# A change to a kernel

A Trainium2 kernel in raw Bass. Each change is traced through the code before it is run; then its result is given, and at the end why.

## The inputs

From the reference program:

~~~python
D_MODEL = 1024
BATCH = 1
SEQ = 512
DEPTH = 1
DEC_BATCH = 1
DEC_SEQ = 64
PAST_LEN = 256
CHUNK = 64
Q_BLOCK = 128
A_QK_DIM = 64
A_V_DIM = 2 * A_QK_DIM
A_HEADS = D_MODEL // 256
A_WIDTH = A_HEADS * A_V_DIM
B_DIM = 64
B_HEADS = D_MODEL // 128
B_WIDTH = B_HEADS * B_DIM
MIX_WIDTH = A_WIDTH + B_WIDTH
IN_SPLITS = [A_WIDTH, 2 * A_WIDTH, 3 * A_WIDTH, 3 * A_WIDTH + B_WIDTH, 3 * A_WIDTH + 2 * B_WIDTH]
IN_COLS = 3 * A_WIDTH + 3 * B_WIDTH
N_EXPERTS = 64
TOP_K = 6
N_GROUPS = 8
TOPK_GROUPS = 4
EXPERTS_PER_GROUP = N_EXPERTS // N_GROUPS
D_EXPERT = D_MODEL // 4
D_SHARED = D_MODEL // 4
ROUTED_SCALE = 2.5
EPS = 1e-6
NEG_INF = -1e30
kernel_name = "hymba_diffattn_stickbreak_moe_adaln_stream_step"
_drawn_inputs = setup_inputs
def setup_inputs(seed: int = 0) -> dict:
    key = jax.random.key(seed)
    ks = jax.random.split(key, 26)
    f32 = jnp.float32
    nrm = lambda k, shape, s: jax.random.normal(k, shape, f32) * s
    d = D_MODEL
    return {
        'x_prompt': nrm(ks[0], (BATCH, SEQ, d), 1.0),
        'x_sample': nrm(ks[1], (DEC_BATCH, DEC_SEQ, d), 1.0),
        'cache_a_k': nrm(ks[2], (DEPTH, DEC_BATCH, PAST_LEN, A_HEADS, 2 * A_QK_DIM), 1.0),
        'cache_a_v': nrm(ks[3], (DEPTH, DEC_BATCH, PAST_LEN, A_HEADS, A_V_DIM), 1.0),
        'cache_b_k': nrm(ks[4], (DEPTH, DEC_BATCH, PAST_LEN, B_HEADS, B_DIM), 1.0),
        'cache_b_v': nrm(ks[5], (DEPTH, DEC_BATCH, PAST_LEN, B_HEADS, B_DIM), 1.0),
        'c_prompt': nrm(ks[6], (BATCH, d), 1.0),
        'c_sample': nrm(ks[7], (DEC_BATCH, d), 1.0),
        'w_ada': nrm(ks[8], (DEPTH, d, 6 * d), 0.5 * d ** -0.5),
        'b_ada': nrm(ks[9], (DEPTH, 6 * d), 0.02),
        'w_in': nrm(ks[10], (DEPTH, d, IN_COLS), d ** -0.5),
        'lam_params': nrm(ks[11], (DEPTH, 4, A_QK_DIM), 0.1),
        'g_sub_a': 1.0 + nrm(ks[12], (DEPTH, A_V_DIM), 0.02),
        'g_sub_b': 1.0 + nrm(ks[13], (DEPTH, B_DIM), 0.02),
        'w_out': nrm(ks[14], (DEPTH, MIX_WIDTH, d), MIX_WIDTH ** -0.5),
        'w_router': nrm(ks[15], (DEPTH, d, N_EXPERTS), d ** -0.5),
        'b_router': nrm(ks[16], (DEPTH, N_EXPERTS), 0.01),
        'w_gate': nrm(ks[17], (DEPTH, N_EXPERTS, d, D_EXPERT), d ** -0.5),
        'w_up': nrm(ks[18], (DEPTH, N_EXPERTS, d, D_EXPERT), d ** -0.5),
        'w_down': nrm(ks[19], (DEPTH, N_EXPERTS, D_EXPERT, d), D_EXPERT ** -0.5),
        'w_shared_gate': nrm(ks[20], (DEPTH, d, D_SHARED), d ** -0.5),
        'w_shared_up': nrm(ks[21], (DEPTH, d, D_SHARED), d ** -0.5),
        'w_shared_down': nrm(ks[22], (DEPTH, D_SHARED, d), D_SHARED ** -0.5),
        'g_final': 1.0 + nrm(ks[23], (d,), 0.02),
    }
def setup_inputs(seed=0):
    import zlib
    import numpy as np
    out = dict(_drawn_inputs(seed))
    spreads = {}
    factors = {'cache_b_k': 3.176, 'g_sub_a': 4.39, 'g_sub_b': 3.524, 'g_final': 2.908}
    for name, (base, spread) in spreads.items():
        noise = np.random.default_rng([zlib.crc32(name.encode()), seed]).standard_normal(out[name].shape)
        drawn = base * np.exp(spread * noise) if base else spread * noise
        out[name] = __import__('jax').numpy.asarray(drawn.astype(out[name].dtype))
    for name, factor in factors.items():
        out[name] = (out[name] * factor).astype(out[name].dtype)
    return out
~~~

## The kernel

This version passes the check below. Parts that the changes do not touch are left out, as marked.

~~~python
from contextlib import ExitStack
import concourse.bass as bass
from concourse import mybir
F32 = mybir.dt.float32
I32 = mybir.dt.int32
U32 = mybir.dt.uint32
ALU = mybir.AluOpType
ACT = mybir.ActivationFunctionType
AX = mybir.AxisListType.X
P = 128
D = 1024
KC = D // P
TP, TS = 512, 64
T = TP + TS
TH = T // 2
NT = TP // P + 1
ROWS = [P, P, P, P, TS]
PAST = 256
PT = PAST // P
HA, HB = 4, 8
DB = 64
NE, NG, EG = 64, 8, 8
TOPK, TOPG = 6, 4
FE = 256
EPS = 1e-6
BIG = 1e30
LAM0 = 0.8 - 0.6
ADA_FIRST = 4
SLOT = 64
# ... lines 30 to 36 stand in the diff
          g_final, y_prompt, y_sample, ak_p, av_p, bk_p, bv_p, ak_s, av_s, bk_s, bv_s):
    ctx = ExitStack()
    with ctx:
        sem = lambda name: ctx.enter_context(nc.semaphore(name))
        N_ARENA = 53000
        arena = ctx.enter_context(nc.sbuf_tensor("arena", [P, N_ARENA], F32))
        bank = [ctx.enter_context(nc.psum_tensor(f"bank{i}", [P, 512], F32)) for i in range(8)]
# ... lines 44 to 48 left out
        def at(base, *shape, dt=F32):
            n = 1
            for s in shape:
                n *= s
            v = arena[:, base:base + n]
            if dt != F32:
                v = v.bitcast(dt)
            if len(shape) == 2:
                v = v.rearrange("p (a b) -> p a b", b=shape[1])
            elif len(shape) == 3:
                v = v.rearrange("p (a b c) -> p a b c", b=shape[1], c=shape[2])
            return v
        G_OUT = 6 + 12 - ADA_FIRST
        a_x = take(NT * D)
        a_h = take(NT * D)
        a_ring = take(3 * 4096)
        a_att = take(KC * T * 2 + KC * PAST + NT * D + PT * D)
        a_tmp = take(7168)
        X = at(a_x, NT, D)
        HT = at(a_h, KC, T)
        OA = at(a_h, NT, D)
        RING = [at(a_ring + 4096 * i, KC, 512) for i in range(3)]
        QT = at(a_att, KC, T)
        OT = QT
        a_kt = a_att + KC * T
        KT = at(a_kt, KC, T)
        a_ckt = a_kt + KC * T
        CKT = at(a_ckt, KC, PAST)
        a_v = a_ckt + KC * PAST
        V = at(a_v, NT, D)
        XN = V
        TC = [at(a_v + 4 * TH * i, 4, TH) for i in range(4)]
        SB = [at(a_ckt, 4, 256), at(a_ckt + 1024, 4, 256), at(a_v + NT * D, 4, 256)]
        UB = [at(a_tmp + 3584 + TH * c, TH) for c in range(2)]
        WB = [at(a_tmp + 3584 + TH * (2 + c), TH) for c in range(2)]
        QK = [(QT, 0, -DB ** -0.5), (KT, 0, 1.0), (QT, 4, DB ** -0.5), (KT, 4, 1.0)]
        CV = at(a_v + NT * D, PT, D)
        BIAS = at(a_tmp, HA, 512)
        KO = [at(a_tmp + o, 512) for o in (2048, 2560, 3072, 5632, 6144, 6656)]
        CK = at(a_tmp + 3584, PT, D)
        a_keep = take(1536)
        SE = [at(a_tmp + 3584, 2, 512), at(a_tmp + 4608, 2, 512), at(a_keep, 2, 512)]
        JUNK = SE[2].rearrange("p a b -> p (a b)")
        WT = at(a_tmp + 5632, 2, 512)
        LK = at(a_tmp, 2, 1536)
        LS = [at(a_tmp + 6144 + 384 * i, 3, P) for i in range(2)]
        AT = at(a_tmp + 3072, 2, 1536)
        H2S = at(a_tmp, NT, D)
        SA = at(a_keep, 2, T)
        r_free = (G_OUT + 2) % 3
        r_late = [i for i in range(3) if i != r_free]
        NS = 5
        DN = [at(a_att + 4096 + 2048 * i, 2, D) for i in (3, 0, 1, 2)] + [at(a_tmp + 5120, 2, D)]
        gu_base = [a_ring + 4096 * r_late[0], a_att, a_ring + 4096 * r_late[1], a_ring + 4096 * r_free, a_h]
# ... lines 103 to 109 stand in the diff
        HGS = at(a_tmp + 2560, 512)
        SI = at(a_tmp + 4224, P)
# ... lines 112 to 118 stand in the diff
        NONES = at(take(P), P)
        UP = at(take(P), P)
        ONES = at(take(P), P)
        SMT = at(take(66), 66)
# ... lines 123 to 128 left out
        ADA_AT = [a_att + FIRST * i for i in range(5)] + [a_v + NT * D, a_tmp + FIRST, a_tmp + 2 * FIRST]
        ADA = [at(b, FIRST) for b in ADA_AT]
        MOD = at(take(96), 48, 2)
# ... lines 132 to 148 left out
        START = at(take(NE + 2), NE + 2, dt=I32)
        W6 = at(take(NT * YK), NT, YK)
        LPX = at(a_keep + 1024, 256)
        LPM = at(a_keep + 1280, 128)
        r0 = [a_att + 4096 + 4 * 2048]
        def rt(*shape, dt=F32):
# ... lines 155 to 160 left out
        SC = rt(NT, NE)
# ... lines 162 to 173 left out
        M = rt(NT, NE)
        LT = at(a_tmp + 6144, 256)
        MS = at(a_tmp + 5120, NT + 1, NE)
        COMB = rt(NT, NE)
        DEN = rt(NT)
        RDEN = rt(NT)
# ... lines 180 to 186 left out
        SL = rt(NT, NE)
        S8 = rt(NT, 8)
# ... lines 189 to 193 left out
        RECI = rt(NT, 8, dt=I32)
        RECF = rt(NT, 8)
        ITEMS = rt(IC)
        PLACES = rt(SLOT)
# ... lines 198 to 214 stand in the diff
        small_ld, x_ld, lam_ld, router_ld, ck_ld, cv_ld, sh_ld = map(sem, ("small_ld", "x_ld", "lam_ld", "router_ld", "ck_ld", "cv_ld", "sh_ld"))
        ring_ld = [sem(f"ring_ld{i}") for i in range(3)]
        ada_ld = [sem(f"ada_ld{i}") for i in range(KC)]
        ht_act, ht_dve = sem("ht_act"), sem("ht_dve")
# ... lines 219 to 223 left out
        sq_done, ms_ready, rs_ready, xn_ready = map(sem, ("sq_done", "ms_ready", "rs_ready", "xn_ready"))
# ... lines 225 to 238 left out
        sg_done, sg_silu, as_ready, sd_done = map(sem, ("sg_done", "sg_silu", "as_ready", "sd_done"))
        mask_ready, pos_done, start_ready, sidx_ready, rec_ready, ohi_ready, ohi_rest, ohp_ready, oh_done, idx_ready = map(
            sem, ("mask_ready", "pos_done", "start_ready", "sidx_ready", "rec_ready", "ohi_ready", "ohi_rest", "ohp_ready", "oh_done", "idx_ready"))
        g2_mm, g2_ready = sem("g2_mm"), sem("g2_ready")
        exp_ld = [sem(f"exp_ld{i}") for i in range(NS)]
        gathered = [sem(f"gathered{i}") for i in range(2)]
        scattered = [sem(f"scattered{i}") for i in range(2)]
        cur_tok, cur_row, hgt_done, hgt_ready, gu_done, silu_done, ac_ready, at_done, ae_ready, dn_done, yo_ready, \
            hg_staged = map(sem, ("cur_tok", "cur_row", "hgt_done", "hgt_ready", "gu_done", "silu_done", "ac_ready", "at_done",
                                  "ae_ready", "dn_done", "yo_ready", "hg_staged"))
        gf_ld, yb_first, w6_ready, acc_ready, y_ready, y_stored, fin_x, init_ready, sc_clear, diag_ready = map(
# ... lines 250 to 255 stand in the diff
        ada_v, in_v, out_v = kp(w_ada[0]), kp(w_in[0]), kp(w_out[0])
        cols = lambda v, n: v[:, :, 512 * n:512 * n + 512]
        G_IN = 0
        SEQ = (0, 1, 3, 4, 2, 5)
# ... lines 260 to 280 left out
        ZS = [(0, 512), (512, 384), (896, 384)]
        def zbank(h, j):
            b = 3 * (h % 2) + min(j, 2)
            o = 256 if j == 3 else 0
# ... lines 285 to 291 stand in the diff
            return v[:, 0:4, HA + h] if h < HB else v[0:TS, 4, HA:HA + HB]
        @block.sync
        def _(sp):
            sp.dma_start(SMALL[0:8, :], c_prompt.rearrange("b (k p) -> (b k) p", p=P)).then_inc(small_ld, 16)
# ... lines 296 to 303 left out
            for k in range(KC):
                sp.dma_start(ADA[k], ada_v[:, k, 0:FIRST]).then_inc(ada_ld[k], 16)
            for g, parts in enumerate(groups):
                if g == G_IN + 3:
                    sp.wait_ge(ada_done, ADA_FIRST)
                    sp.dma_start(WR, kp(w_router[0])).then_inc(router_ld, 16)
                    sp.dma_start(BR, b_router.to_broadcast([P, NE])).then_inc(router_ld, 16)
                if g == G_ADA:
# ... lines 312 to 314 left out
                    sp.dma_start(CK[:, :, 512:D], cache_b_k[0, 0].rearrange("(j p) h d -> p j (h d)", p=P)).then_inc(ck_ld, 16)
                    sp.dma_start(CV[:, :, 0:512], cache_a_v[0, 0].rearrange("(j p) h d -> p j (h d)", p=P)).then_inc(cv_ld, 16)
                    sp.dma_start(CV[:, :, 512:D], cache_b_v[0, 0].rearrange("(j p) h d -> p j (h d)", p=P)).then_inc(cv_ld, 16)
# ... lines 318 to 321 left out
                if g == 0:
                    for k in range(0, KC, 2):
                        sp.dma_start(RING[0][:, k:k + 2, :], in_v[:, k:k + 2, 0:512]).then_inc(in0_ld[k // 2], 16)
                    continue
                for view, a, b in parts:
                    sp.dma_start(RING[g % 3][:, :, a:b], view).then_inc(ring_ld[g % 3], 16)
# ... lines 328 to 330 left out
            def load_down(e, j):
                sp.dma_start(DN[j], w_down[0, bass.ds(e, 1)].rearrange("e (f p) n -> p (e f) n", p=P)).then_inc(exp_ld[j], 16)
            sp.wait_ge(*used(G_OUT - 1))
            sp.dma_start(WSG[:, :, 0:FE], kp(w_sg[0])).then_inc(sh_ld, 16)
            sp.dma_start(WSG[:, :, FE:2 * FE], kp(w_su[0])).then_inc(sh_ld, 16)
# ... lines 336 to 342 left out
            sp.wait_ge(start_ready, 1)
            load_down(4, 4)
            sp.wait_ge(exp_ld[4], 16)
# ... lines 346 to 351 stand in the diff
                    sp.wait_ge(dn_done, first + 1)
                    load_down(e + (NS - 1), (j + NS - 1) % NS)
                first = sp.value_load(START[0:1, bass.ds(e + 1, 1)], min_val=1, max_val=NI)
                sp.wait_ge(gu_done, first)
                load_wide(e + NS, j)
            for j in range(NS):
                refill(j, j, j > 0)
            with sp.Fori(0, (NE - NS) // NS - 1) as g:
                for j in range(NS):
                    refill(g * NS + (j + NS), j, True)
            for e in range((NE - NS) // NS * NS, NE - NS):
                refill(e, e % NS, True)
# ... lines 364 to 372 stand in the diff
            sp.wait_ge(scattered[1], (pairs + 1) * 16)
            sp.wait_ge(gathered[0], (pairs + 2) * 16)
# ... lines 375 to 384 stand in the diff
                dst = y_prompt[0, t * P:t * P + P, :] if t < 4 else y_sample[0]
                sp.dma_start(dst, X[0:r, t, :]).then_inc(y_stored, 16)
            sp.wait_ge(y_stored, 16 * NT)
        @block.gpsimd
        def _(pool):
            n = [0]
            def chain(ins):
                n[0] += 1
                ins.then_inc(pool_s, 1)
                pool.wait_ge(pool_s, n[0])
            pool.memset(IDENT, 0.0)
# ... lines 396 to 400 left out
            pool.affine_select(out=IDENT, in_=IDENT, compare_op=ALU.not_equal, fill=1.0, base=0, pattern=[[-1, P]], channel_multiplier=1)
# ... lines 402 to 410 left out
            for a, (kp_o, ks_o) in enumerate(((ak_p, ak_s), (bk_p, bk_s))):
                for t in range(NT):
# ... lines 413 to 415 left out
                    pool.dma_start(dst.rearrange("s h d -> s (h d)"), KO[u % 6][0:ROWS[t], :]).then_inc(ko_stored[u % 6], 16)
# ... lines 417 to 421 left out
            def later_logs(h):
# ... lines 423 to 431 left out
                pool.tensor_tensor(ls[:, 0, :], lk[:, ZO[2] + P:ZO[2] + 2 * P], lk[:, ZO[3]:ZO[3] + P], ALU.add).then_inc(ls_ready, 1)
# ... lines 433 to 435 left out
                pool.tensor_tensor(ls[:, 2, :], lk[:, ZO[1] + 2 * P:ZO[1] + 3 * P], ls[:, 0, :], ALU.add).then_inc(ls_ready, 1)
# ... lines 437 to 476 left out
            for t in (0, 2):
                if t:
                    pool.wait_ge(oh_done, TOPK * (t - 1))
                for k in range(TOPK):
                    pool.tensor_scalar(OHI[0][:, k, :], ITEMS, COLF[:, t, k:k + 1], None, ALU.is_equal).then_inc(ohi_ready, 1)
# ... lines 482 to 488 left out
            def gather(i, x, column):
                pool.tensor_copy(ICUR[:, x:x + 1], column).then_inc(cur_tok, 1)
                pool.wait_ge(cur_tok, i + 1)
                pool.sem_inc(pool_mark)
                pool.indirect_dma_start(HG[x], None, h2_halves, bass.IndirectOffsetOnAxis(ap=ICUR[:, x:x + 1], axis=0),
                                        bounds_check=2 * T - 1, oob_is_err=False).then_inc(gathered[x], 16)
            def scatter(i, x):
                pool.tensor_copy(ICUR[:, 2 + x:3 + x], IDX[:, 1, bass.ds(i, 1)]).then_inc(cur_row, 1)
                pool.wait_ge(cur_row, i + 1)
                pool.sem_inc(pool_mark)
                pool.indirect_dma_start(y_halves, bass.IndirectOffsetOnAxis(ap=ICUR[:, 2 + x:3 + x], axis=0), YO[x], None,
                                        bounds_check=2 * T * YK - 1, oob_is_err=False).then_inc(scattered[x], 16)
            gather(0, 0, IDX[:, 0, 1:2])
            gather(1, 1, IDX[:, 0, 2:3])
            pool.wait_ge(yo_ready, 1)
            for x in range(2):
                pool.indirect_dma_start(y_halves, bass.IndirectOffsetOnAxis(ap=IDX[:, 1, 0:1], axis=0), YO[x], None,
                                        bounds_check=2 * T * YK - 1, oob_is_err=False).then_inc(scattered[x], 16)
            pool.wait_ge(hg_staged, 1)
            gather(2, 0, IDX[:, 0, 3:4])
            with pool.Fori(0, pairs) as g:
                for x in range(2):
                    i = g * 2 + x
                    pool.wait_ge(hg_staged, i + 2)
                    pool.sem_inc(pool_mark)
                    gather(i + 3, 1 - x, IDX[:, 0, bass.ds(i + 4, 1)])
                    pool.wait_ge(yo_ready, i + 2)
                    pool.sem_inc(pool_mark)
                    scatter(i, x)
            pool.wait_ge(yo_ready, pairs * 2 + 2)
            pool.sem_inc(pool_mark)
# ... lines 520 to 529 left out
        def _(pe):
# ... lines 531 to 569 left out
            def ada_first(k):
                pe.wait_ge(ada_ld[k], 16)
# ... lines 572 to 600 left out
            pe.transpose(bank[7][:, 0:66], SMALL[0:66, :], IDENT[0:66, 0:66]).then_inc(small_t, 1)
# ... lines 602 to 762 left out
            def b_scores(h):
# ... lines 764 to 767 left out
                for j in ((2, 3, 1, 0) if h < HB else (2, 1, 0)):
# ... lines 769 to 775 left out
                    else:
                        r = P if j < PT else TS
                        unread(j)
                        for x, g in enumerate((0, 2, 4, 6, 1, 3, 5, 7)):
# ... lines 780 to 783 left out
                            k = CKT[o:o + DB, 4 + g // 2, j * P:j * P + P] if j < PT else KT[o:o + DB, 4 + g // 2, TP:T]
                            last = pe.matmul(bank[3 * (h % 2) + j][0:r, g * TS:g * TS + TS], k, QT[o:o + DB, 4 + g // 2, TP:T],
                                             start=(g == 0), stop=True, skip_group_check=True)
                        last.then_inc(z_done, 1)
            def b_sums(h):
                for j in ((3, 2, 1, 0) if h < HB else (2, 1, 0)):
# ... lines 790 to 802 left out
                    else:
                        r = P if j < PT else TS
                        out = bank[3 * (h % 2) + j][0:r, :]
                        last = pe.matmul(out, NTRI[0:r, 0:r], LK[0:r, h % 2, j * 512:j * 512 + 512], start=False, stop=True, skip_group_check=True)
                        for l in range(j + 1, 3):
                            rl = P if l < PT else TS
                            last = pe.matmul(out, NONES[0:rl, 0:r], LK[0:rl, h % 2, l * 512:l * 512 + 512], start=False, stop=True, skip_group_check=True)
# ... lines 810 to 816 stand in the diff
                    pe.wait_ge(ob_evac, h)
                else:
                    pe.wait_ge(proj_dve, NT)
# ... lines 820 to 859 left out
            on_rows(16, 0, 5, 6).then_inc(g1_mm, 1)
# ... lines 861 to 865 left out
            on_rows(16, 1, 7, 4).then_inc(g1_mm, 1)
# ... lines 867 to 908 left out
            def shared_in(m):
                wide(WSG, HT, m, *SGB[m]).then_inc(sg_done, 1)
            pe.wait_ge(sh_ld, 32)
# ... lines 912 to 918 left out
            for u in range(NT * TOPK):
                t, k = divmod(u, TOPK)
                if t in (0, 2):
                    pe.wait_ge(ohi_ready, t // 2 * TOPK + k + 1)
# ... lines 923 to 943 left out
            def down(j):
                for f in range(2):
                    for n in range(2):
                        last = pe.matmul(bank[3][n * SLOT:n * SLOT + SLOT, :], AE[:, f, :], DN[j][:, f, 512 * n:512 * n + 512], start=(f == 0), stop=(f == 1))
                last.then_inc(dn_done, 1)
            def turn_out():
                pe.transpose(bank[2][:, 0:P], AC, IDENT).then_inc(at_done, 1)
            def item(i, j, before, ahead=None):
                pe.wait_ge(hgt_ready, i + 1)
                pe.wait_ge(ac_ready, i + 1)
                gate_up(j)
                after = pe.value_load(START[0:1, bass.ds(ahead, 1)], min_val=1, max_val=NI) if ahead is not None else None
                turn_out()
                pe.wait_ge(hg_staged, i + 2)
                pe.sem_inc(pe_mark)
                turn_in()
                pe.wait_ge(ae_ready, i + 1)
                pe.wait_ge(yo_ready, i + 1)
                pe.sem_inc(pe_mark)
                down(before)
                return after
# ... lines 965 to 968 left out
            def experts(e, count, turns):
                lo = pe.value_load(START[0:1, bass.ds(e, 1)], min_val=0, max_val=NI - 1)
                hi = pe.value_load(START[0:1, bass.ds(e + 1, 1)], min_val=1, max_val=NI)
                for j in range(count):
                    pe.wait_ge(exp_ld[j], (turns + 1) * 48)
                    pe.sem_inc(pe_mark)
                    after = item(lo, j, (j + NS - 1) % NS, e + (j + 2) if j < count - 1 else None)
                    with pe.If_lt(pe.to_reg(lo + 1), pe.to_reg(hi)):
# ... lines 977 to 983 stand in the diff
            pe.wait_ge(ac_ready, items + 1)
            turn_out()
# ... lines 986 to 1015 stand in the diff
                routed_out(t)
        @block.scalar
        def _(act):
            n = [0]
            def chain(ins):
                n[0] += 1
                ins.then_inc(act_s, 1)
                act.wait_ge(act_s, n[0])
            def squares(t, junk, done, before):
                r = ROWS[t]
                act.wait_ge(done, before)
                act.activation(junk[0:r, :], X[0:r, t, :], ACT.Square, accum_out=SS[0:r, t:t + 1]).then_inc(done, 1)
            def turned(r, dst, scale, shift, ks=range(1, KC, 2)):
                for k in ks:
                    act.wait_ge(tr_done, 9 * r + k + 1)
                    if scale:
                        ins = act.activation(dst[:, k, 0:TP], bank[k % 4][:, :], ACT.Identity, scale=scale(k), bias=shift(k) if shift else 0.0)
                    else:
                        ins = act.copy(dst[:, k, 0:TP], bank[k % 4][:, :])
# ... lines 1035 to 1039 left out
            for t in range(NT):
                squares(t, JUNK, sq_done, t)
# ... lines 1042 to 1047 left out
            for k in range(1, KC, 2):
                for s, c in ((0, slice(0, TP)), (1, slice(TP, T))):
                    ins = act.activation(HT[:, k, c], HT[:, k, c], ACT.Identity, scale=MOD[:, 8 + k, s:s + 1], bias=MOD[:, k, s:s + 1])
                ins.then_inc(ht_act, 1)
            def keys_out(q):
                act.wait_ge(kb_done, q + 1)
                b = bank[5 + q % 2]
                if q < 2 * NT:
# ... lines 1056 to 1058 left out
                    act.copy(KO[q % 6][0:r, :], b[0:r, :]).then_inc(kb_evac, 1)
                else:
                    j, a = divmod(q - 2 * NT, 2)
                    act.copy(CKT[:, 4 * a:4 * a + 4, j * P:j * P + P], b.rearrange("p (m c) -> p m c", c=P)).then_inc(kb_evac, 1)
            for i, (dst, m, s) in enumerate(QK):
                for c in range(2):
# ... lines 1065 to 1067 left out
                    act.activation(UB[c], bank[c][:, 0:TH], ACT.Copy, scale=s).then_inc(st_act, 1)
                for c in range(2):
                    act.wait_ge(st_pe, 14 * i + 3 + c)
                    act.activation(dst[:, m + c, 0:TH], bank[c][:, 0:TH], ACT.Copy, scale=s).then_inc(st_act, 1)
# ... lines 1072 to 1084 left out
            def a_exp(u):
                i, h = UNITS[u]
                r = ROWS[i]
                for m in range(2):
                    act.wait_ge(sa_read, 2 * u + m + 1)
                    s = SE[u % 3][0:r, m, 0:KEYS[i]]
                    act.activation(s, s, ACT.Exp, scale=-1.0, bias=MINS[0:r, u % 3, m:m + 1], accum_out=SUMS[0:r, i, h, m:m + 1]).then_inc(ea_done, 1)
            def a_turned(u):
# ... lines 1093 to 1100 left out
                if i < 4:
                    act.copy(WT[:, u % 2, 0:KEYS[i]], b[:, 0:KEYS[i]]).then_inc(wta_evac, 1)
# ... lines 1103 to 1107 left out
            def a_out(u):
# ... lines 1109 to 1114 left out
                act.copy(a_home(i, h), bank[6][0:r, 0:P]).then_inc(oa_evac, 1)
# ... lines 1116 to 1126 left out
            def b_fade(h):
                for x, s in enumerate((2, 1, 0)):
# ... lines 1129 to 1131 left out
                    act.activation(v, v, ACT.Exp, scale=-1.0).then_inc(fade_ready, 1)
# ... lines 1133 to 1145 left out
            def b_out(h):
                act.wait_ge(pvb_done, h + 1)
                if h < HB:
                    act.copy(OA[:, 0:4, 512 + h * DB:512 + h * DB + DB], bank[7][:, 0:4 * DB].rearrange("p (t d) -> p t d", d=DB)).then_inc(ob_evac, 1)
                else:
                    act.copy(OA[0:TS, 4, 512:768], bank[7][0:TS, 0:256])
                    act.copy(OA[0:TS, 4, 768:D], bank[7][TS:P, 0:256]).then_inc(ob_evac, 1)
# ... lines 1153 to 1181 left out
            act.copy(LT, bank[5][:, 0:256]).then_inc(lt_evac, 1)
# ... lines 1183 to 1189 left out
            act.activation(SC[:, 0:4, :].rearrange("p (h j) e -> p j h e", j=2), bank[5][:, 0:4 * NE].rearrange("p (j h e) -> p j h e", h=2, e=NE), ACT.Sigmoid)
            act.wait_ge(logit_done, 2)
            act.activation(SC[0:TS, 4, :], bank[4][0:TS, 0:NE], ACT.Sigmoid).then_inc(sc_ready, 1)
            for t in range(NT):
                r = ROWS[t]
                b = 0 if t % 2 == 0 else 6
                act.wait_ge(h2t_done, t + 1)
                rows = H2S[0:r, t, :].rearrange("p (k q) -> p k q", q=P)
                act.copy(rows[:, :, 0:64], bank[b][0:r, :].rearrange("p (q k) -> p k q", k=KC))
                act.copy(rows[:, :, 64:P], bank[b + 1][0:r, :].rearrange("p (q k) -> p k q", k=KC)).then_inc(h2_evac, 1)
                act.wait_ge(h2_evac, t + 1)
                act.dma_start(h2_rows[t * P:t * P + r, :], H2S[0:r, t, :]).then_inc(h2_stored, 16)
            for m in range(2):
                act.wait_ge(sg_done, m + 1)
                for x in range(2):
                    ins = act.activation(SA[:, m, x * TH:x * TH + TH], bank[SGB[m][x]][:, 0:TH], ACT.Silu)
                ins.then_inc(sg_silu, 1)
            act.wait_ge(h2_stored, 16 * NT)
            act.activation(AC, IDENT, ACT.Copy, scale=0.0).then_inc(ac_ready, 1)
            act.wait_ge(start_ready, 1)
            pairs = act.value_load(START[0:1, NE + 1:NE + 2], min_val=1, max_val=NI // 2)
            def stage(i, x, count):
                act.wait_ge(gathered[x], count)
                act.copy(HGS, HG[x]).then_inc(hg_staged, 1)
# ... lines 1214 to 1216 left out
            with act.Fori(0, pairs) as g:
                act.activation(CT[:, 0, 2:3], CT[:, 0, 3:4], ACT.Silu)
                for x in range(2):
                    i = g * 2 + x
                    act.wait_ge(at_done, i + 1)
                    act.copy(AE.rearrange("p f s -> p (f s)"), bank[2][:, 0:P]).then_inc(ae_ready, 1)
                    act.wait_ge(gu_done, i + 1)
                    act.activation(SI, bank[0][:, 0:P], ACT.Silu).then_inc(silu_done, 1)
                    act.wait_ge(hgt_done, i + 2)
# ... lines 1226 to 1236 stand in the diff
            act.wait_ge(gu_done, pairs * 2)
            act.wait_ge(w6_ready, 1)
# ... lines 1239 to 1252 stand in the diff
            for t in range(NT):
                if t + 2 < NT:
# ... lines 1255 to 1261 stand in the diff
            def chain(ins):
                n[0] += 1
                ins.then_inc(dve_s, 1)
                dve.wait_ge(dve_s, n[0])
            def mod_later():
                dve.wait_ge(mod_mm, 12)
                for a, b in ((ADA_FIRST, 8), (8, 10), (10, 12)):
                    ins = dve.scalar_tensor_tensor(out=MOD[:, 4 * a:4 * b, :], in0=bank[6][:, 8 * (a - ADA_FIRST):8 * (b - ADA_FIRST)].rearrange("p (c s) -> p c s", s=2),
                                                   scalar=float(a == 8), in1=SMT[:, 16 + 4 * a:16 + 4 * b].unsqueeze(2).to_broadcast([P, 4 * (b - a), 2]),
                                                   op0=ALU.add, op1=ALU.add)
                ins.then_inc(mod_ready, ADA_LATER)
            def mod_first():
                dve.wait_ge(mod_mm, ADA_FIRST)
                for x in range(2):
                    ins = dve.scalar_tensor_tensor(out=MOD[:, 8 * x:8 * x + 8, :], in0=bank[6][:, 16 * x:16 * x + 16].rearrange("p (c s) -> p c s", s=2),
                                                   scalar=float(x), in1=SMT[:, 16 + 8 * x:24 + 8 * x].unsqueeze(2).to_broadcast([P, 8, 2]),
                                                   op0=ALU.add, op1=ALU.add)
                ins.then_inc(mod_ready, ADA_FIRST)
            def means(t0, t1):
                dve.tensor_scalar(SS[:, t0:t1], SS[:, t0:t1], 1.0 / D, EPS, ALU.mult, ALU.add).then_inc(ms_ready, 1)
            def norm(t):
                r = ROWS[t]
                dve.tensor_scalar(XN[0:r, t, :], X[0:r, t, :], RS[0:r, t:t + 1], None, ALU.mult).then_inc(xn_ready, 1)
            def turned(r, dst, scale, shift, ks=range(0, KC, 2)):
                for k in ks:
                    dve.wait_ge(tr_done, 9 * r + k + 1)
                    if shift:
                        dve.tensor_scalar(dst[:, k, 0:TP], bank[k % 4][:, :], scale(k, 0), shift(k, 0), ALU.mult, ALU.add).then_inc(tr_dve, 1)
                    elif scale:
                        dve.tensor_scalar(dst[:, k, 0:TP], bank[k % 4][:, :], scale(k, 0), None, ALU.mult).then_inc(tr_dve, 1)
                    else:
                        dve.tensor_copy(dst[:, k, 0:TP], bank[k % 4][:, :]).then_inc(tr_dve, 1)
# ... lines 1294 to 1296 left out
                if not scale:
                    dve.tensor_copy(dst[:, :, TP:T], bank[4][:, :].rearrange("p (k s) -> p k s", s=TS)).then_inc(tr_dve, 1)
# ... lines 1299 to 1316 left out
            dve.tensor_reduce(LAM[0:1, :], lm, AX, ALU.add).then_inc(lam_sum, 1)
# ... lines 1318 to 1328 left out
            dve.wait_ge(sq_done, NT)
# ... lines 1330 to 1374 left out
            def added(out, src, s, to):
                dve.scalar_tensor_tensor(out=out, in0=bank[src][:, 0:TH], scalar=s, in1=to, op0=ALU.mult, op1=ALU.add).then_inc(st_dve, 1)
# ... lines 1377 to 1404 left out
            def a_read(u):
# ... lines 1406 to 1410 left out
                for m in range(2):
                    dve.tensor_tensor_reduce(SE[u % 3][0:r, m, 0:k], BIAS[0:r, h, BOFF[i]:BOFF[i] + k], bank[2 * (u % 2) + m][0:r, 0:k], 1.0, 3e38,
                                             ALU.add, ALU.min, MINS[0:r, u % 3, m:m + 1]).then_inc(sa_read, 1)
            def a_weights(u):
# ... lines 1415 to 1420 left out
                dve.scalar_tensor_tensor(out=SE[u % 3][0:r, 1, 0:k], in0=SE[u % 3][0:r, 1, 0:k], scalar=co, in1=SE[u % 3][0:r, 0, 0:k],
                                         op0=ALU.mult, op1=ALU.add).then_inc(wa_ready, 1)
# ... lines 1423 to 1458 left out
            def a_mean():
# ... lines 1460 to 1463 left out
                dve.tensor_scalar(OS[:, :, 0:HA], OS[:, :, 0:HA], 1.0 / P, None, ALU.mult).then_inc(osa_ready, 1)
            def a_norm(t):
# ... lines 1466 to 1469 left out
                dve.tensor_tensor(a, o, OR[0:r, t, 0:HA].unsqueeze(2).to_broadcast([r, HA, P]), ALU.mult).then_inc(on_ready, 1)
            def b_heads(h):
                return OA[:, 0:4, 512 + h * DB:512 + h * DB + DB] if h < HB else OA[0:TS, 4, 512:D].rearrange("p (h d) -> p h d", d=DB)
            def b_mean(h):
# ... lines 1474 to 1478 left out
                dve.tensor_scalar(m, m, 1.0 / DB, EPS, ALU.mult, ALU.add).then_inc(osb_ready, 1)
            def b_norm(h):
                dve.wait_ge(orb_ready, h + 1)
                o = b_heads(h)
                dve.tensor_tensor(o, o, b_stat(OR, h).unsqueeze(2).to_broadcast([P, 4, DB] if h < HB else [TS, HB, DB]), ALU.mult).then_inc(on_ready, 1)
# ... lines 1484 to 1520 left out
            for t in range(NT):
# ... lines 1522 to 1532 left out
                dve.tensor_tensor(X[0:r, t, :], X[0:r, t, :], XN[0:r, t, :], ALU.add).then_inc(x1_ready, 1)
                if t == 4:
                    turned(2, HT, scale2, shift2, (4, 6))
                dve.wait_ge(sq_done, NT + t + 1)
# ... lines 1537 to 1548 left out
            dve.memset(SC, 0.5).then_inc(sc_clear, 1)
# ... lines 1550 to 1593 left out
            chain(dve.tensor_tensor_scan(INC, NB, ZE, 0.0, ALU.add, ALU.add))
            chain(dve.tensor_tensor(STF[:, 0:NE], INC, NB, ALU.subtract))
            chain(dve.tensor_scalar(NB_I[:, 0:1], INC[:, NE - 1:NE], 1.0, None, ALU.add))
            dve.tensor_scalar(START[:, NE:NE + 1], NB_I[:, 0:1], 1, 1, ALU.logical_shift_right, ALU.logical_shift_left)
            dve.tensor_scalar(START[:, NE + 1:NE + 2], NB_I[:, 0:1], 1, None, ALU.logical_shift_right)
            dve.tensor_copy(START[:, 0:NE], STF[:, 0:NE]).then_inc(start_ready, 1)
            chain(dve.tensor_scalar(SBE, STF[:, 0:NE], float(SLOT), float(SLOT + 1), ALU.mult, ALU.add))
            chain(dve.tensor_tensor(SL, bank[6][:, 0:NT * NE].rearrange("p (t e) -> p t e", e=NE), SBE.unsqueeze(1).to_broadcast([P, NT, NE]), ALU.add))
            chain(dve.tensor_tensor(SL, SL, M, ALU.mult))
            for t in range(NT):
                last = dve.max(S8[:, t, :], SL[:, t, :])
            chain(last)
            chain(dve.tensor_scalar(SIDX, S8, 1.0, None, ALU.subtract))
# ... lines 1607 to 1612 left out
            for t in range(NT):
                if t >= 2:
                    dve.wait_ge(oh_done, TOPK * (t - 1))
                if t not in (0, 2):
                    dve.tensor_tensor(OHI[t % 2], ITEMS.unsqueeze(1).to_broadcast([P, TOPK, IC]), COLF[:, t, 0:TOPK].unsqueeze(2).to_broadcast([P, TOPK, IC]),
                                      ALU.is_equal).then_inc(ohi_rest, 1)
                each = [P, TOPK, SLOT]
                chain(dve.tensor_tensor(OHP[t % 2], PLACES.unsqueeze(1).to_broadcast(each), PLF[:, t, 0:TOPK].unsqueeze(2).to_broadcast(each), ALU.is_equal))
                dve.tensor_tensor(OHP[t % 2], OHP[t % 2], RECF[:, t, 0:TOPK].unsqueeze(2).to_broadcast(each), ALU.mult).then_inc(ohp_ready, 1)
            dve.wait_ge(h2_stored, 16 * NT)
            dve.memset(YO[0], 0.0)
            dve.memset(YO[1], 0.0).then_inc(yo_ready, 1)
            dve.wait_ge(oh_done, NT * TOPK)
            dve.tensor_scalar(IDX[0:SLOT, 1, :], bank[7][0:SLOT, 0:IC], float(NONE), None, ALU.add)
# ... lines 1627 to 1632 stand in the diff
            for f in range(2):
                dve.wait_ge(sg_silu, f + 1)
                dve.wait_ge(sg_done, 3 + f)
                for x in range(2):
                    a = SA[:, f, x * TH:x * TH + TH]
                    ins = dve.tensor_tensor(a, a, bank[SGB[2 + f][x]][:, 0:TH], ALU.mult)
            ins.then_inc(as_ready, 1)
            pairs = dve.value_load(START[0:1, NE + 1:NE + 2], min_val=1, max_val=NI // 2)
            def out_rows(i, x, count):
                dve.wait_ge(dn_done, i + 1)
                dve.wait_ge(scattered[x], count)
                dve.tensor_copy(YO[x], bank[3][:, :]).then_inc(yo_ready, 1)
            with dve.Fori(0, pairs) as g:
                for x in range(2):
                    i = g * 2 + x
                    dve.wait_ge(hgt_done, i + 2)
                    dve.tensor_copy(hgt, bank[1][:, :]).then_inc(hgt_ready, 1)
                    dve.wait_ge(silu_done, i + 1)
                    dve.wait_ge(at_done, i + 1)
# ... lines 1652 to 1669 stand in the diff
                dve.tensor_scalar(SS[:, t:t + 1], SS[:, t:t + 1], 1.0 / D, EPS, ALU.mult, ALU.add).then_inc(ms_ready, 1)
                dve.wait_ge(rs_ready, 2 + NT + t)
# ... lines 1672 to 1681 stand in the diff
                    a = acc[:, 512 * n:512 * n + 512]
                    ins = dve.tensor_tensor(a, a, sd_out(t, n), ALU.add)
# ... lines 1684 to 1690 stand in the diff
                if t == 0:
                    dve.wait_ge(gf_ld, 16)
                else:
                    finish(t - 1)
# ... lines 1695 to 1698 left out
_OUTS = [(1, TP, D), (1, TS, D), (1, 1, TP, HA, P), (1, 1, TP, HA, P), (1, 1, TP, HB, DB), (1, 1, TP, HB, DB),
         (1, 1, TS, HA, P), (1, 1, TS, HA, P), (1, 1, TS, HB, DB), (1, 1, TS, HB, DB)]
def kernel(**inputs):
# ... lines 1702 to 1706 left out
    for name in _INS:
        a = np.ascontiguousarray(inputs[name])
        arrays[f"in_{name}"] = a
        args.append(nc.dram_tensor(f"in_{name}", a.shape, F32, kind="ExternalInput").ap())
    for i, shape in enumerate(_OUTS):
        args.append(nc.dram_tensor(f"out_{i}", shape, F32, kind="ExternalOutput").ap())
# ... lines 1713 to 1715 left out
~~~

## The check

Each version is built for the chip and then run in the instruction-level simulator with its race detector on. The run must end, and the outputs must be finite and agree with the reference within bounds. A version can fail by a data race, a semaphore race, a deadlock, NaN or inf, wrong values, a read of memory that it has not written, or a refusal by the build. The simulator fills memory that was never written with NaN and refuses most reads of bytes that still belong to an earlier tile.

## Change 1, to the kernel above

~~~diff
--- before.py
+++ after.py
@@ -30,7 +30,7 @@
 NI = NE + T * TOPK // SLOT
 IC = NI + 4
 YK = 8
-YP = 4
+ON_PE = [(5, 4, 3, 2), (5, 4, 3, 2), (5, 4, 3), (5, 4, 3), (5, 4, 3, 2)]
 NONE = 1 << 14
 def build(nc, x_prompt, x_sample, cache_a_k, cache_a_v, cache_b_k, cache_b_v, c_prompt, c_sample, w_ada, b_ada,
           w_in, lam_params, g_sub_a, g_sub_b, w_out, w_router, b_router, w_gate, w_up, w_down, w_sg, w_su, w_sd,
@@ -103,7 +103,7 @@
         GUE = [at(b, 2, KC, FE) for b in gu_base]
         GE = [w[:, 0, :, :] for w in GUE]
         UE = [w[:, 1, :, :] for w in GUE]
-        WSG, WSD = RING[r_free], DN[0]
+        WSG = RING[r_free]
         HG = [at(a_tmp + 512 * i, 512) for i in range(2)]
         YO = [at(a_tmp + 1024 + 512 * i, 512) for i in range(2)]
         HGT = at(a_tmp + 2048, 4, 2, SLOT)
@@ -112,7 +112,7 @@
         AC = at(a_tmp + 4352, P)
         AE = at(a_tmp + 4480, 2, SLOT)
         G1 = at(a_tmp + 5120, 2, D)
-        G2 = at(a_tmp + 5120, 2, D)
+        G2 = [at(a_h + 4096, D), at(a_tmp + 6144, D)]
         GF = at(a_tmp + 3200, D)
         IDENT = at(take(P), P)
         NTRI = at(take(P), P)
@@ -198,17 +198,16 @@
         oh_base = r0[0]
         OHI = [rt(TOPK, IC) for _ in range(2)]
         OHP = [rt(TOPK, SLOT) for _ in range(2)]
+        WSD = at(oh_base, 2, D)
         EJ = at(a_tmp + 4736, TOPK, NE)
-        DIAG = at(a_tmp + 2048, 2, YP, P)
-        YB = [[(0, at(a_ring, TOPK, D))],
-              [(0, at(a_ring + 6144, TOPK, D))],
-              [(0, at(a_att, TOPK, D))],
-              [(0, at(a_att + 6144, 4, D)), (4, at(a_tmp, 2, D))],
-              [(0, at(a_h, 5, D)), (5, at(oh_base, 1, D))]]
+        DIAG = at(a_tmp + 2048, 2, 4, P)
+        FREED = {5: 4, 4: 0, 3: 1, 2: 2, 1: 3}
+        YW = {k: at(gu_base[j], 4, D) for k, j in FREED.items()}
+        YW[0] = at(a_att + 4096, 4, 2 * D)[:, :, D:2 * D]
+        YS = {k: DN[j][0:TS, 0, :] for k, j in FREED.items()}
+        YS[0] = at(a_tmp, D)[0:TS]
         def y_row(t, k):
-            for first, part in YB[t]:
-                if first <= k < first + part.shape[1]:
-                    return part[0:ROWS[t], k - first, :]
+            return YW[k][:, t, :] if t < 4 else YS[k]
         h2_rows = nc.dram_tensor("h2_rows", (T, D), F32, kind="Internal").ap()
         y_rows = nc.dram_tensor("y_rows", (T * YK, D), F32, kind="Internal").ap()
         pe_mark, pool_mark = sem("pe_mark"), sem("pool_mark")
@@ -250,6 +249,8 @@
             sem, ("gf_ld", "yb_first", "w6_ready", "acc_ready", "y_ready", "y_stored", "fin_x",
                   "init_ready", "sc_clear", "diag_ready"))
         yb_ld = [sem(f"yb_ld{i}") for i in range(NT)]
+        rank_ld = {k: ada_ld[k] for k in (5, 4, 3, 2)}
+        RANK_IN = 16 + 32
         block = ctx.enter_context(nc.Block())
         def kp(w):
             return w.rearrange("(k p) n -> p k n", p=P)
@@ -285,7 +286,8 @@
             return bank[b][:, o:o + ZW[j]]
         WOB = [(0, 1), (2, 3), (5, 6), (0, 1)]
         SGB = [(2, 3), (0, 1), (4, 5), (6, 7)]
-        SDB = [(0, 1), (2, 3), (4, 5), (6, 7), (0, 0)]
+        SDB = [(4, 5), (6, 7), (0, 1), (2, 3), (4, 4)]
+        HALF_TURNS = 4
         def sd_out(t, n):
             return bank[SDB[t][n]][0:P, :] if t < 4 else bank[SDB[t][n]][n * TS:n * TS + TS, :]
         def b_stat(v, h):
@@ -346,6 +348,7 @@
             sp.wait_ge(sg_done, 4)
             load_wide(3, 3)
             load_wide(4, 4)
+            sp.dma_start(WSD, w_sd[0].rearrange("(f p) n -> p f n", p=P)).then_inc(sh_ld, 16)
             def refill(e, j, down):
                 if down:
                     first = sp.value_load(START[0:1, bass.ds(e, 1)], min_val=1, max_val=NI)
@@ -364,9 +367,13 @@
             first = sp.value_load(START[0:1, NE - NS:NE - NS + 1], min_val=1, max_val=NI)
             sp.wait_ge(dn_done, first + 1)
             load_down(NE - 1, (NE - 1) % NS)
-            first = sp.value_load(START[0:1, NE - 3:NE - 2], min_val=1, max_val=NI)
-            sp.wait_ge(dn_done, first + 1)
-            sp.dma_start(WSD, w_sd[0].rearrange("(f p) n -> p f n", p=P)).then_inc(sh_ld, 16)
+            y_ranks = y_rows.rearrange("(t k) d -> t k d", k=YK)
+            for k, after in ((5, NE - 4), (4, NE - 3), (3, NE - 2), (2, NE - 1)):
+                items = sp.value_load(START[0:1, after:after + 1], min_val=1, max_val=NI)
+                sp.wait_ge(scattered[0], (items // 2 + 2) * 16)
+                sp.wait_ge(scattered[1], ((items + 1) // 2 + 1) * 16)
+                sp.dma_start(YW[k], y_ranks[0:TP, k, :].rearrange("(t p) d -> p t d", p=P)).then_inc(rank_ld[k], 16)
+                sp.dma_start(YS[k], y_ranks[TP:T, k, :]).then_inc(rank_ld[k], 16)
             sp.dma_start(GF, g_final.rearrange("(a n) -> a n", a=1).to_broadcast([P, D])).then_inc(gf_ld, 16)
             pairs = sp.value_load(START[0:1, NE + 1:NE + 2], min_val=1, max_val=NI // 2)
             sp.wait_ge(scattered[0], (pairs + 2) * 16)
@@ -375,10 +382,8 @@
             sp.wait_ge(gathered[1], (pairs + 1) * 16)
             sp.wait_ge(hg_staged, pairs * 2 + 2)
             for t in range(NT):
-                r = ROWS[t]
-                rows = y_rows[t * P * YK:(t * P + r) * YK, :].rearrange("(p k) d -> p k d", k=YK)
-                for k, part in YB[t]:
-                    sp.dma_start(part[0:r], rows[:, k:k + part.shape[1], :]).then_inc(yb_ld[t], 16)
+                for k in (1, 0):
+                    sp.dma_start(y_row(t, k), y_ranks[t * P:t * P + ROWS[t], k, :]).then_inc(yb_ld[t], 16)
             for t in range(NT):
                 sp.wait_ge(y_ready, t + 1)
                 r = ROWS[t]
@@ -810,7 +815,7 @@
                         last.then_inc(p_done, 1)
             def on_rows(first, s, a, b):
                 for k in range(KC):
-                    last = pe.matmul(bank[(a, b)[k // 4]][:, (k % 4) * P:(k % 4 + 1) * P], MOD[:, first + k, s:s + 1].to_broadcast([P, P]), IDENT, start=True, stop=True)
+                    last = pe.transpose(bank[(a, b)[k // 4]][:, (k % 4) * P:(k % 4 + 1) * P], MOD[:, first + k, s:s + 1].to_broadcast([P, P]), IDENT)
                 return last
             def b_values(h):
                 if h >= 1:
@@ -977,7 +982,17 @@
                         with pe.Fori(lo + 1, hi) as i:
                             item(i, j, j)
                     lo, hi = hi, after
-            with pe.Fori(0, NE // NS) as g:
+            def shared_out(t):
+                r = ROWS[t]
+                for f, n in ((0, 0), (1, 0), (0, 1), (1, 1)) if t < 4 else ((0, 0), (0, 1), (1, 0), (1, 1)):
+                    pe.matmul(sd_out(t, n), SA[:, f, t * P:t * P + r], WSD[:, f, 512 * n:512 * n + 512], start=(f == 0), stop=False)
+            with pe.Fori(0, HALF_TURNS) as g:
+                experts(g * NS, NS, g)
+            pe.wait_ge(as_ready, 1)
+            pe.wait_ge(sh_ld, 48)
+            shared_out(0)
+            shared_out(1)
+            with pe.Fori(HALF_TURNS, NE // NS) as g:
                 experts(g * NS, NS, g)
             experts(NE // NS * NS, NE % NS, NE // NS)
             items = pe.value_load(START[0:1, NE:NE + 1], min_val=1, max_val=NI)
@@ -986,30 +1001,23 @@
             pe.wait_ge(ae_ready, items + 1)
             pe.wait_ge(yo_ready, items + 1)
             down(3)
-            pe.wait_ge(as_ready, 1)
-            for s in range(2):
-                on_rows(40, s, (4, 6)[s], (5, 7)[s]).then_inc(g2_mm, 1)
-            def shared_out(t):
-                r = ROWS[t]
-                for f, n in ((0, 0), (1, 0), (0, 1), (1, 1)) if t < 4 else ((0, 0), (0, 1), (1, 0), (1, 1)):
-                    pe.matmul(sd_out(t, n), SA[:, f, t * P:t * P + r], WSD[:, f, 512 * n:512 * n + 512], start=(f == 0), stop=False)
+            pe.wait_ge(hgt_ready, items + 1)
+            on_rows(40, 0, 0, 1).then_inc(g2_mm, 1)
+            pe.wait_ge(yo_ready, items + 2)
+            on_rows(40, 1, 2, 3).then_inc(g2_mm, 1)
             def routed_out(t):
                 r = ROWS[t]
                 pe.wait_ge(diag_ready, t + 1)
-                pe.wait_ge(yb_ld[t], 16 * len(YB[t]))
-                for k in range(YP):
+                for x, k in enumerate(ON_PE[t]):
+                    pe.wait_ge(rank_ld[k], RANK_IN)
                     for n in range(2):
-                        last = pe.matmul(sd_out(t, n), DIAG[0:r, t % 2, k, 0:r], y_row(t, k)[:, 512 * n:512 * n + 512], start=False, stop=(k == YP - 1))
+                        last = pe.matmul(sd_out(t, n), DIAG[0:r, t % 2, x, 0:r], y_row(t, k)[:, 512 * n:512 * n + 512], start=False, stop=(k == ON_PE[t][-1]))
                 last.then_inc(sd_done, 1)
-            pe.wait_ge(sh_ld, 48)
-            pe.wait_ge(hgt_ready, items + 1)
-            shared_out(0)
-            pe.wait_ge(yo_ready, items + 2)
-            shared_out(1)
+            routed_out(0)
             for t in range(2):
                 pe.wait_ge(g2_ready, t + 1)
                 shared_out(2 + t)
-            for t in range(NT):
+            for t in range(1, NT):
                 if t == 4:
                     pe.wait_ge(acc_ready, 1)
                     shared_out(4)
@@ -1226,11 +1234,6 @@
                     stage(i + 2, x, (g + 2) * 16)
             act.wait_ge(at_done, pairs * 2 + 1)
             act.copy(AE.rearrange("p f s -> p (f s)"), bank[2][:, 0:P]).then_inc(ae_ready, 1)
-            for s in range(2):
-                act.wait_ge(g2_mm, s + 1)
-                for n in range(2):
-                    ins = act.copy(G2[:, s, 512 * n:512 * n + 512], bank[(4, 6)[s] + n][:, :])
-                ins.then_inc(g2_ready, 1)
             act.wait_ge(hg_staged, pairs * 2 + 2)
             act.wait_ge(hgt_ready, pairs * 2 + 1)
             act.wait_ge(hgt_done, pairs * 2 + 1)
@@ -1239,14 +1242,19 @@
             def diagonals(t):
                 if t >= 2:
                     act.wait_ge(sd_done, t - 1)
-                for k in range(YP):
-                    ins = act.activation(DIAG[:, t % 2, k, :], IDENT, ACT.Copy, scale=W6[:, t, k:k + 1])
+                for x, k in enumerate(ON_PE[t]):
+                    ins = act.activation(DIAG[:, t % 2, x, :], IDENT, ACT.Copy, scale=W6[:, t, k:k + 1])
                 ins.then_inc(diag_ready, 1)
             def first_term(t):
-                acc = y_row(t, YP)
-                act.wait_ge(yb_ld[t], 16 * len(YB[t]))
-                act.activation(acc, acc, ACT.Copy, scale=W6[0:ROWS[t], t, YP:YP + 1]).then_inc(yb_first, 1)
+                acc = y_row(t, 1)
+                act.wait_ge(yb_ld[t], 32)
+                act.activation(acc, acc, ACT.Copy, scale=W6[0:ROWS[t], t, 1:2]).then_inc(yb_first, 1)
             diagonals(0)
+            for s in range(2):
+                act.wait_ge(g2_mm, s + 1)
+                for n in range(2):
+                    ins = act.copy(G2[s][:, 512 * n:512 * n + 512], bank[2 * s + n][:, :])
+                ins.then_inc(g2_ready, 1)
             diagonals(1)
             first_term(0)
             first_term(1)
@@ -1255,7 +1263,7 @@
                     diagonals(t + 2)
                     first_term(t + 2)
                 act.wait_ge(fin_x, t + 1)
-                squares(t, y_row(t, 1) if t < 4 else YB[4][0][1][:, 1, :], sq_done, 2 * NT + t)
+                squares(t, y_row(t, 0), sq_done, 2 * NT + t)
         @block.vector
         def _(dve):
             n = [0]
@@ -1627,6 +1635,18 @@
             chain(dve.tensor_scalar(IDX[SLOT:P, 1, :], bank[7][SLOT:P, 0:IC], float(NONE + 1), None, ALU.add))
             chain(dve.tensor_scalar(IDX[:, 0, :], IDX[:, 1, :], 4, 1, ALU.logical_shift_right, ALU.logical_shift_left))
             dve.tensor_scalar(IDX[SLOT:P, 0, :], IDX[SLOT:P, 0, :], 1, None, ALU.bitwise_or).then_inc(idx_ready, 1)
+            chain(dve.tensor_tensor(COMB, SC, M, ALU.mult))
+            chain(dve.tensor_reduce(DEN, COMB, AX, ALU.add))
+            chain(dve.tensor_scalar(DEN, DEN, 1e-38, None, ALU.max))
+            chain(dve.reciprocal(RDEN, DEN))
+            chain(dve.tensor_scalar(RDEN, RDEN, 2.5, None, ALU.mult))
+            chain(dve.tensor_tensor(COMB, COMB, RDEN.unsqueeze(2).to_broadcast([P, NT, NE]), ALU.mult))
+            for t in range(NT):
+                for k in range(TOPK):
+                    ins = dve.scalar_tensor_tensor(out=EJ[:, k, :], in0=SL[:, t, :], scalar=S8[:, t, k:k + 1], in1=COMB[:, t, :],
+                                                   op0=ALU.is_equal, op1=ALU.mult, accum_out=W6[:, t, k:k + 1])
+                chain(ins)
+            dve.sem_inc(w6_ready)
             hgt = HGT.rearrange("p c h s -> p (c h s)")
             dve.wait_ge(hgt_done, 1)
             dve.tensor_copy(hgt, bank[1][:, :]).then_inc(hgt_ready, 1)
@@ -1652,18 +1672,6 @@
                     dve.tensor_tensor(AC, SI, bank[0][:, P:2 * P], ALU.mult).then_inc(ac_ready, 1)
                     out_rows(i, x, (g + 1) * 16)
             out_rows(pairs * 2, 0, (pairs + 1) * 16)
-            chain(dve.tensor_tensor(COMB, SC, M, ALU.mult))
-            chain(dve.tensor_reduce(DEN, COMB, AX, ALU.add))
-            chain(dve.tensor_scalar(DEN, DEN, 1e-38, None, ALU.max))
-            chain(dve.reciprocal(RDEN, DEN))
-            chain(dve.tensor_scalar(RDEN, RDEN, 2.5, None, ALU.mult))
-            chain(dve.tensor_tensor(COMB, COMB, RDEN.unsqueeze(2).to_broadcast([P, NT, NE]), ALU.mult))
-            for t in range(NT):
-                for k in range(TOPK):
-                    ins = dve.scalar_tensor_tensor(out=EJ[:, k, :], in0=SL[:, t, :], scalar=S8[:, t, k:k + 1], in1=COMB[:, t, :],
-                                                   op0=ALU.is_equal, op1=ALU.mult, accum_out=W6[:, t, k:k + 1])
-                chain(ins)
-            dve.sem_inc(w6_ready)
             def finish(t):
                 r = ROWS[t]
                 dve.wait_ge(sq_done, 2 * NT + t + 1)
@@ -1672,10 +1680,11 @@
                 dve.scalar_tensor_tensor(out=X[0:r, t, :], in0=X[0:r, t, :], scalar=RS[0:r, t:t + 1], in1=GF[0:r, :], op0=ALU.mult, op1=ALU.mult).then_inc(y_ready, 1)
             def routed(t):
                 r = ROWS[t]
-                acc = y_row(t, YP)
-                dve.wait_ge(yb_ld[t], 16 * len(YB[t]))
+                acc = y_row(t, 1)
                 dve.wait_ge(yb_first, t + 1)
-                for k in range(YP + 1, TOPK):
+                dve.wait_ge(rank_ld[2], RANK_IN)
+                dve.wait_ge(yb_ld[t], 32)
+                for k in [k for k in (2, 0) if k not in ON_PE[t]]:
                     chain(dve.scalar_tensor_tensor(out=acc, in0=y_row(t, k), scalar=W6[0:r, t, k:k + 1], in1=acc, op0=ALU.mult, op1=ALU.add))
                 dve.wait_ge(sd_done, t + 1)
                 for n in range(2):
@@ -1684,7 +1693,7 @@
                 ins.then_inc(acc_ready, 1)
                 dve.wait_ge(acc_ready, t + 1)
                 dve.wait_ge(g2_ready, 2)
-                chain(dve.tensor_tensor(acc, acc, G2[0:r, t // 4, :], ALU.mult))
+                chain(dve.tensor_tensor(acc, acc, G2[t // 4][0:r, :], ALU.mult))
                 dve.tensor_tensor(X[0:r, t, :], X[0:r, t, :], acc, ALU.add).then_inc(fin_x, 1)
             for t in range(NT):
                 routed(t)
~~~

### Trace

1. Hunks in order.
- `YP` goes; `ON_PE` lists the ranks each tile sums on PE.
- `WSD` leaves `DN[0]` for `at(oh_base, 2, D)`.
- `G2` becomes two buffers, at `a_h + 4096` and `a_tmp + 6144`.
- `DIAG` keeps 2×4×128. `YB` gives way to `YW`/`YS`, rank-major, in freed weight slots.
- `rank_ld` reuses `ada_ld[2..5]`; `RANK_IN` is 48.
- `SDB` is permuted; `HALF_TURNS = 4`.
- SP: `WSD` loads early, ranks 5..2 load during the expert loop, ranks 1 and 0 after it.
- PE: `on_rows` uses transpose; `shared_out(0)` and `(1)` run mid-loop; the `Fori` is split; the tail is reordered.
- ACT: the G2 copies move after `diagonals(0)`.
- DVE: the `W6` computation moves before the expert loop; `routed` changes.

2. Slots. 64 experts over 5 slots: the last users are slot 4 expert 59, slot 0 expert 60, slot 1 expert 61, slot 2 expert 62, slot 3 expert 63. `FREED` sends rank 5 to slot 4 after `START[60]`, rank 4 to slot 0 after `START[61]`, rank 3 to slot 1 after `START[62]`, rank 2 to slot 2 after `START[63]`, and rank 1 to slot 3 at the end. Each boundary is the one just after the slot's last expert.

3. Is rank k complete in `y_rows` by then? `dve.max` returns `S8` in descending order of `SL`, and `SL` grows with expert number through `SBE`. Rank 0 is thus the highest expert, so rank 5 has an expert of at most 58, rank 4 at most 59, rank 3 at most 60, rank 2 at most 61. The loads follow experts 59, 60, 61 and 62. The early reads are complete for any routing.

4. Scatter counts. `item(i)` runs `down` for item i−1, so the output of item m leaves in scatter m+1, on x = (m+1)%2. With N = `START[after]`, scatters 1..N are needed. On x=0 the even indices 0..N number N//2+1, plus the initial scatter: N//2+2. On x=1 the odd ones number (N+1)//2, plus one. The waits `(items // 2 + 2) * 16` and `((items + 1) // 2 + 1) * 16` match. N=1: 2 and 2. N=60: 32 and 31. Can two scatters of one x be in flight and fill the count early? `out_rows` waits `scattered[x], count` before refilling `YO[x]`, so they serialize and the count is exact.

5. Does that wait also cover the slot overwrite? Scatter N follows `yo_ready`, which follows `dn_done` for item N−1, and PE completes matmuls in order, so that item's gate/up and down reads are over. Expert 60's first item calls `down(4)` for expert 59's last item, and that is the output being awaited. The slot is free. All expert loads were issued before this SP loop, the last being `load_down(NE - 1, ...)`, so the new waits hold back no weights and make no cycle.

6. DRAM overlap: the rank reads run while later scatters write `y_rows`. The rows differ, since later items hold ranks not being read and the dummy column points beyond `bounds_check`. Could the detector charge a scatter with the whole tensor? The original already has the two `x` scatters in flight together on the same tensor with no wait between them, which suggests addresses are taken from the indices, though they share a queue. The printed code cannot settle this fully; it remains a residual risk.

7. Overlaps in words. `YW[5]` = a_h 0..4096 and `G2[0]` = a_h 4096..5120, inside NT*D = 5120. `G2[1]` = a_tmp 6144..7168 is row 1 of `DN[4]`; `YS[5]` is row 0. `YW[0]` takes the second halves of the four 2048-word blocks from a_att+4096; `YS[1..4]` take first halves. `YS[0]` = a_tmp 0..1024 is `HG`, loaded after the `gathered` and `hg_staged` totals. `HT` at a_h ends at 4608, under `G2[0]`; its PE reads precede `sg_done` 4. `YW`, `YS` and `G2` are disjoint from one another throughout.

8. `WSD` at `oh_base`: OHI is 2×6×122 = 1464 words (NI=118, IC=122) and OHP 768, together 2232, above 2048. Are the one-hot reads over when SP loads it after `sg_done` 4? Lines of the PE's shared_in order are left out. But `shared_in(3)` writes banks 6 and 7, and DVE reads `bank[7]` for `IDX` before reading bank 7 again for the shared product. Were `shared_in(3)` ahead of the one-hot sums in bank 7, one would destroy the other. So the fourth `sg_done` follows the one-hot matmuls, and PE order closes it.

9. `sh_ld`: 32 for the gate/up halves, whose PE wait precedes `sg_done`, then 16 for `WSD`: 48. `as_ready` comes from DVE before its pair loop, so the mid-loop waits hold no cycle. `ada_ld[2..5]` had 16 each, long consumed; two DMAs of 16 make 48, the full count.

10. W6 earlier. EJ is a_tmp 4736..5120; `H2S` covers it, but DVE has passed `h2_stored` 16*NT. AE ends at 4608 and `DN[4]` starts at 5120. M, SL and S8 are complete by DVE's earlier chains, and SC by its wait for `sc_ready`. W6 has its own `take`. The chain counter is Python-side, and the printed lines of the DVE loop call no `chain`, so its numbering stays consistent.

11. PSUM. Items use banks 0 to 3: 1, 2 and 3 in printed lines, 0 by the SI read. `shared_out(0)` and `(1)` take 4/5 and 6/7 after `as_ready`, which follows DVE's last reads there. The first matmul in each bank has start=True and later ones accumulate; nothing else writes those banks until tile 4. Tile 4 uses bank 4 after `acc_ready` 1, when DVE has read it.

12. G2 banks: `on_rows(40, 0, 0, 1)` needs 0 and 1 free. `ac_ready` items+1 covers bank 0 and `hgt_ready` items+1 covers bank 1. `ae_ready` items+1 covers bank 2, and `yo_ready` items+2 (1 initial, 2·pairs, 1 final) covers bank 3; `START[NE]` is 2·pairs, so the totals are reached. `shared_out(2)` into 0/1 waits `g2_ready` 1, and `(3)` into 2/3 waits 2, matching ACT's copy order.

13. Transpose in `on_rows`: fp32 in and out, [P,P] broadcast column against IDENT, out = in.T @ identity, so row m holds MOD over n, as the matmul gave. The PSUM page of the Trainium skill says transposes write the input dtype, here fp32. Later users of those banks in the tail begin with start=True.

14. Tail order. ACT: `diagonals(0)` then the G2 copies. PE: both `on_rows`, then `routed_out(0)` waiting `diag_ready` 1. Neither waits on the other's later step. `diagonals(2)` waits `sd_done` 1, delivered by `routed_out(0)`. DIAG over HGT/HGS is still guarded by `gu_done`, `hg_staged` and `hgt_ready`.

15. Sum coverage: tiles 0, 1, 4 put 5,4,3,2 on PE, 1 on ACT, 0 on DVE; tiles 2, 3 put 5,4,3 on PE, 1 on ACT, 2 and 0 on DVE. Every rank once. DVE waits `rank_ld[2]` 48 and `yb_ld[t]` 32. `squares` uses `y_row(t, 0)` as junk only after `fin_x`, past DVE's read of it.

16. Weighing: no fault found. The riskiest new access is the early rank read of `y_rows`; it is closed by `sp.wait_ge(scattered[0], (items // 2 + 2) * 16)` with its partner and the descending order of `S8`. What remains is how the detector treats an indirect write. The forecast is a pass.

Verdict before the run: it passes the check (chance of passing: 79 in 100).

### Result

The version passed the check. It also gave the right result on a Trainium2 chip.

## Why change 1 passed

A near version failed with a data race:

~~~text
RaceCondition: Single-core race (core 0)
WRITE(arena) without proper synchronization with prior op READ(arena) which is PE instruction #3447, but this WRITE is only synchronized with PE instructions through #3425. The current op is SDMA packets on HWDGE queue of SP (qSPDynamicHW) engines 0,1,2,3,4,5,6,7,8,9,10,11,12,13,14,15 (#238 on engine 0).
Prior Instruction I-3942 :  PE Matmult out=[dt.float32@bank3_set:[[512, 64], [1, 512]]] in=[dt.float32@arena_set+46080:[[53000, 128], [1, 512]], dt.float32@arena_set+45440:[[53000, 128], [1, 64]]] start_tensor_calc=True stop_tensor_calc=False tile_size=(128, 64) tile_position=(0, 0) 
[cut]
~~~

From that version to this one:

~~~diff
--- before.py
+++ after.py
@@ -371,6 +371,6 @@
             for k, after in ((5, NE - 4), (4, NE - 3), (3, NE - 2), (2, NE - 1)):
                 items = sp.value_load(START[0:1, after:after + 1], min_val=1, max_val=NI)
-                sp.wait_ge(scattered[0], ((items + 1) // 2 + 1) * 16)
-                sp.wait_ge(scattered[1], (items // 2 + 1) * 16)
+                sp.wait_ge(scattered[0], (items // 2 + 2) * 16)
+                sp.wait_ge(scattered[1], ((items + 1) // 2 + 1) * 16)
                 sp.dma_start(YW[k], y_ranks[0:TP, k, :].rearrange("(t p) d -> p t d", p=P)).then_inc(rank_ld[k], 16)
                 sp.dma_start(YS[k], y_ranks[TP:T, k, :]).then_inc(rank_ld[k], 16)
~~~

The easiest break is overwriting expert weights still being read. `YS[5]` is row 0 of `DN[4]`, and `down(4)` for expert 59's last item runs inside the next item. With N = `START[60]`, that `down` feeds scatter index N, so for these waits on `scattered` to cover the slot they have to count scatters 0..N: N//2+1 on x=0 and (N+1)//2 on x=1, plus one initial scatter each. `(items // 2 + 2) * 16` and `((items + 1) // 2 + 1) * 16` are those counts. Scatter N follows `yo_ready`, which follows `dn_done` of that `down`.

The near version waited for `(items + 1) // 2 + 1` and `items // 2 + 1`, one scatter short: 0..N-1. Its message shows an SP DMA writing the arena against a PE matmul into bank 3 with start true and stop false, the f=0 step of `down`. Its moving operand at 46080 is 640 words above the stationary one at 45440, as `DN[4]` (`a_tmp + 5120`) is above `AE` (`a_tmp + 4480`). The write is the `YS[5]` load: of the loads behind the changed waits, it alone touches `DN[4]`.

The data read was not the issue: rank 5 holds experts up to 58, whose last output leaves in scatter N-1 at the latest, and the near version did wait for that scatter. The rule comes from the code and message: the DMA needs a wait that covers the slot's last `down`.

The trace in hindsight. The forecast was right. Step 5 decided it, with the counts of step 4: both hold on recount, N=1 gives 2 and 2, N=60 gives 32 and 31. Step 5 names the very read that the near version's message reports. Step 8 rested partly on left-out PE lines, inferring their order from the two uses of bank 7; the pass agrees with it. Step 6 left open how the detector treats rank reads beside later scatters; the simulator accepted them. Step 3's row layout of `y_rows` by rank also leans on left-out record lines; the right result supports it.

To carry over. When a load is moved into a weight slot while the pipelined loop still runs, count the semaphore to the slot's last reader, here the `down` that runs one item late, as well as to the data being loaded. Recount the parity split for scatters 0..N and for scatters 0..N-1.
